# A change to a kernel

A Trainium2 kernel in Tile. Each change is traced through the code before it is run; then its result is given, and at the end why.

## The inputs

From the reference program:

~~~python
D_MODEL = 1024
BATCH = 1
SEQ = 1024
DEPTH = 1
DEC_BATCH = 8
DEC_SEQ = 8
PAST_LEN = 8192
PAGE_SIZE = 128
D_MIX = D_MODEL
D_CONV = D_MIX // 2
CONV_GROUPS = 8
CONV_W = 31
D_V = D_MIX - D_CONV
GLA_HEADS = 4
D_K = D_V // 2
HEAD_K = D_K // GLA_HEADS
HEAD_V = D_V // GLA_HEADS
GATE_RANK = 16
GATE_NORM = 16.0
CHUNK = 64
EPS = 1e-6
SPLITS_SIZES = (D_CONV, D_CONV, D_CONV, D_K, D_K, D_V, D_V, GATE_RANK)
D_IN = sum(SPLITS_SIZES)
SPLIT_POINTS = tuple(int(s) for s in np.cumsum(SPLITS_SIZES)[:-1])
kernel_name = "hymba_conformer_conv_gla_decoder_step"
_first_inputs = setup_inputs
_narrow_inputs = setup_inputs
_drawn_inputs = setup_inputs
def setup_inputs(seed: int = 0) -> dict:
    key = jax.random.key(seed)
    ks = jax.random.split(key, 20)
    f = jnp.float32
    nrm = lambda k_, shp, s: jax.random.normal(k_, shp, f) * s
    return {
        "x_prompt": nrm(ks[0], (BATCH, SEQ, D_MODEL), 1.0),
        "x_sample": nrm(ks[1], (DEC_BATCH, DEC_SEQ, D_MODEL), 1.0),
        "cache_conv": nrm(ks[2], (DEPTH, DEC_BATCH, CONV_W - 1, D_CONV), 0.5),
        "state_gla": nrm(ks[3], (DEPTH, DEC_BATCH, GLA_HEADS, HEAD_K, HEAD_V), 0.5),
        "norm_g": 1.0 + nrm(ks[4], (DEPTH, D_MODEL), 0.02),
        "w_in": nrm(ks[5], (DEPTH, D_MODEL, D_IN), D_MODEL ** -0.5),
        "w_alpha": nrm(ks[6], (DEPTH, GATE_RANK, D_K), GATE_RANK ** -0.5),
        "b_alpha": nrm(ks[7], (DEPTH, D_K), 0.1),
        "conv_w": nrm(ks[8], (DEPTH, CONV_W, D_CONV), CONV_W ** -0.5),
        "conv_b": nrm(ks[9], (DEPTH, D_CONV), 0.02),
        "cn_g": 1.0 + nrm(ks[10], (DEPTH, D_CONV), 0.02),
        "cn_b": nrm(ks[11], (DEPTH, D_CONV), 0.02),
        "w_pw": nrm(ks[12], (DEPTH, D_CONV, D_CONV), D_CONV ** -0.5),
        "b_pw": nrm(ks[13], (DEPTH, D_CONV), 0.02),
        "gla_g": 1.0 + nrm(ks[14], (DEPTH, HEAD_V), 0.02),
        "w_out": nrm(ks[15], (DEPTH, D_MIX, D_MODEL), D_MIX ** -0.5),
        "final_g": 1.0 + nrm(ks[16], (D_MODEL,), 0.02),
    }
def setup_inputs(seed=0):
    import zlib
    import numpy as np
    out = dict(_first_inputs(seed))
    spreads = {}
    factors = {'conv_b': 5.859, 'cn_g': 8.0, 'cn_b': 8.0, 'b_pw': 7.462, 'gla_g': 7.493, 'final_g': 2.863}
    for name, (base, spread) in spreads.items():
        noise = np.random.default_rng([zlib.crc32(name.encode()), seed]).standard_normal(out[name].shape)
        drawn = base * np.exp(spread * noise) if base else spread * noise
        out[name] = __import__('jax').numpy.asarray(drawn.astype(out[name].dtype))
    for name, factor in factors.items():
        out[name] = (out[name] * factor).astype(out[name].dtype)
    return out
def setup_inputs(seed=0):
    out = dict(_narrow_inputs(seed))
    wider = {'cn_g': 5.33, 'cn_b': 5.04, 'b_pw': 4.15, 'gla_g': 4.18, 'final_g': 3.23}
    for name, times in wider.items():
        mean = out[name].mean()
        out[name] = (mean + times * (out[name] - mean)).astype(out[name].dtype)
    return out
def setup_inputs(seed=0):
    import zlib
    import numpy as np
    out = dict(_drawn_inputs(seed))
    spreads = {}
    factors = {}
    for name, (base, spread) in spreads.items():
        noise = np.random.default_rng([zlib.crc32(name.encode()), seed]).standard_normal(out[name].shape)
        drawn = base * np.exp(spread * noise) if base else spread * noise
        out[name] = __import__('jax').numpy.asarray(drawn.astype(out[name].dtype))
    for name, factor in factors.items():
        out[name] = (out[name] * factor).astype(out[name].dtype)
    return out
~~~

## The kernel

This version passes the check below. Parts that the changes do not touch are left out, as marked.

~~~python
from contextlib import ExitStack
import numpy as np
import concourse.bass as bass
from concourse import mybir
F32 = mybir.dt.float32
F32R = mybir.dt.float32r
U32 = mybir.dt.uint32
AF = mybir.ActivationFunctionType
ALU = mybir.AluOpType
PSUM = bass.MemoryType.PSUM
P = 128
DM = 1024
KT = 8
SEQ = 1024
NB = 8
LB = 8
NTOK = SEQ + NB * LB
NTT = 9
CW = 31
CHUNKS = [(0, 384), (384, 384), (768, 320)]
CT = 4
EPS = 1e-6
GN = 1.0 / 16.0
C_NG, C_BA, C_CW, C_CB, C_CG, C_CBT, C_BP, C_GG, C_EPS, NPAR = 0, 8, 10, 134, 138, 142, 146, 150, 151, 152
K_ID, K_J, K_BLK, K_1H, K_1D, K_MP, K_MS, K_RST, NCST = 0, 128, 256, 384, 512, 640, 768, 832, 832 + 704
E_A, E_GL, E_ZC, E_Q, E_K, E_V, E_ZG, E_LR = 0, 512, 1024, 1536, 1792, 2048, 2560, 3072
MT_ORDER = []
for _i in range(4):
    MT_ORDER += [("gl", _i), ("a", _i)]
MT_ORDER += [("q", 0), ("k", 0), ("q", 1), ("k", 1)]
MT_ORDER += [("zc", _i) for _i in range(4)] + [("zg", _i) for _i in range(4)]
MT_COL = {"a": E_A, "gl": E_GL, "zc": E_ZC, "q": E_Q, "k": E_K, "zg": E_ZG}
# ... lines 33 to 72 stand in the diff
        unit = ctx.enter_context(tc.tile_pool(name="unit", bufs=NUNIT))
        wst = ctx.enter_context(tc.tile_pool(name="wst", bufs=2))
        wl = ctx.enter_context(tc.tile_pool(name="wl", bufs=NW))
# ... lines 76 to 93 stand in the diff
        one_h = cst[:, K_1H:K_1H + P]
        one_d = cst[:, K_1D:K_1D + P]
        mask_p = cst[:, K_MP:K_MP + P].bitcast(U32)
        mask_s = cst[0:64, K_MS:K_MS + 64].bitcast(U32)
        def reset(c):
            return cst[:, K_RST:K_RST + 384] if c < 2 else cst[:, K_RST + 384:K_RST + 704]
# ... lines 100 to 115 stand in the diff
        def x_load(c):
# ... lines 117 to 123 stand in the diff
            acc = None
            ms = pt(f"ms{c}")
            if c == 0:
                for k in range(KT):
                    sq = un(f"sq{c}_{k}")
                    act(sq[:, :n], xs[(c, k)][:, :n], AF.Square)
                    mm(ms[:, :n], one_d, sq[:, :n], k == 0, k == KT - 1)
            else:
                for k in range(KT):
                    sq = un(f"sq{c}_{k}")
                    act(sq[:, :n], xs[(c, k)][:, :n], AF.Square)
                    if acc is None:
                        acc = sq
                    else:
                        tt(acc[:, :n], acc[:, :n], sq[:, :n], ALU.add)
                mm(ms[:, :n], one_d, acc[:, :n], True, True)
            rs = un(f"rs{c}")
            act(rs[:, :n], ms[:, :n], AF.Ln, bias=eps)
            act(rs[:, :n], rs[:, :n], AF.Exp, scale=-0.5)
            for k in range(KT):
                xk = xs[(c, k)]
                stt(xk[:, :n], xk[:, :n], pc(C_NG + k), rs[:, :n], ALU.mult, ALU.mult)
# ... lines 146 to 155 stand in the diff
        def wtile(kind, i):
            return [load_split(f"{kind}{i}_{h}", A["w_in"][mt[(kind, i)]][:, 4 * h:4 * h + 4, :], 4, P)
                    for h in range(2)]
        def proj_chunk(name, w, c):
            t0, n = CHUNKS[c]
            ps = pt(f"p_{name}_{c}")
            for k in range(KT):
                hi, lo = w[k // 4]
                r_h, r_l = hh[k][c][:, :n], hl[k][c][:, :n]
                mm(ps[:, :n], hi[:, k % 4, :], r_h, k == 0, False)
                mm(ps[:, :n], hi[:, k % 4, :], r_l, False, False)
                mm(ps[:, :n], lo[:, k % 4, :], r_h, False, k == KT - 1)
            return ps[:, :n]
        cv = {}
        u_p = {}
        conv_ops = []
        def conv_start(ct):
            u, us = u_p[ct], u_s[ct]
            def tap(j):
# ... lines 175 to 194 stand in the diff
            pg = proj_chunk(f"gl{ct}", w, c)
            sig[(ct, c)] = s = un(f"sig{ct}_{c}")
            act(s[:, :n], pg, AF.Sigmoid)
        def a_chunk(ct, w, c):
# ... lines 199 to 216 stand in the diff
        def v_weights(p):
            cols = 272 if p == 0 else 256
            return cols, [load_split(f"v{p}{i}", A[f"wv{p}"][i], 2, cols) for i in range(4)]
        def v_tile(p, w, tk):
            cols, w = w
            rows = P if tk < 8 else 64
            c = min(tk // 3, 2)
            off = tk * P - CHUNKS[c][0]
# ... lines 225 to 231 stand in the diff
                vt[p][8] = v = v_s[p]
            ps = pt(f"pv{p}_{tk}")
            o = ps[:rows, :cols]
            for k in range(KT):
                hi, lo = w[k // 2]
                mm(o, hh[k][c][:, ts_], hi[:, k % 2, :], k == 0, False)
                mm(o, hh[k][c][:, ts_], lo[:, k % 2, :], False, False)
                mm(o, hl[k][c][:, ts_], hi[:, k % 2, :], False, k == KT - 1)
# ... lines 240 to 246 stand in the diff
                for a in range(2):
                    tt(sv[:rows, a, 32:48].bitcast(F32R), src, sv[:rows, a, 0:16], ALU.subtract)
# ... lines 249 to 255 stand in the diff
        gx = {}
        def gates(p, c):
            t0, n = CHUNKS[c]
            pg = pt(f"pg{p}_{c}")
            mm(pg[:, :n], was[:, p * P:(p + 1) * P], lrT[c][:, :n], True, True)
            b = pc(C_BA + p)
# ... lines 262 to 295 stand in the diff
        def q_chunk(p, w, c):
            ep, em, eE, eB, bl = gx[(p, c)]
            n = CHUNKS[c][1]
            ps = proj_chunk(f"q{p}", w, c)
            stt(ep[:, :n], ps, 0.125, ep[:, :n], ALU.mult, ALU.mult)
            stt(eB[:, :n], ps, 0.125, eB[:, :n], ALU.mult, ALU.mult)
        def k_chunk(p, w, c):
            ep, em, eE, eB, bl = gx[(p, c)]
            n = CHUNKS[c][1]
            ps = proj_chunk(f"k{p}", w, c)
            tt(em[:, :n], ps, em[:, :n], ALU.mult)
            tt(eE[:, :n], ps, eE[:, :n], ALU.mult)
        def gla_tile(p, tk):
# ... lines 309 to 311 left out
            qm, km, kd, qd, bl = gx[(p, c)]
            v = vslice(p, tk)
            if tk == 0:
                for j in range(2):
                    o_t[2 * p + j] = bt(f"o{2 * p + j}")
            ph = [pt(f"ph{p}_{tk}_{j}") for j in range(2)]
            for j in range(2):
                r = slice(64 * j, 64 * j + 64)
# ... lines 320 to 329 stand in the diff
                if tk > 0:
                    mm(ph[j][:, P:2 * P], St[p][r, :], qd[r, s], True, False)
                mm(ph[j][:, P:2 * P], v[:, j * P:(j + 1) * P], at[j], tk == 0, True)
            pS = pt(f"pS{p}_{tk}")
# ... lines 334 to 353 stand in the diff
            qm, km, kd, qd, bl = gx[(p, 2)]
            v = v_s[p]
            S0 = S0s[p]
            ph = [pt(f"phs{p}_{j}") for j in range(2)]
            at = [at_s[2 * p + j] for j in range(2)]
            for j in range(2):
# ... lines 360 to 369 stand in the diff
                mm(ph[j][:, P:P + 64], v[:, j * P:(j + 1) * P], at[j], True, False)
                for b in range(NB):
                    mm(ph[j][:, P + b * LB:P + (b + 1) * LB], S0[r, b, :],
# ... lines 373 to 383 stand in the diff
                    r = slice(64 * j, 64 * j + 64)
# ... lines 385 to 392 stand in the diff
        def o_norm(h, c):
            t0, n = CHUNKS[c]
            o = o_t[h][:, t0:t0 + n]
            sq = un(f"osq{h}_{c}")
            act(sq[:, :n], o, AF.Square)
            ps = pt(f"on{h}_{c}")
            mm(ps[:, :n], one_h, sq[:, :n], True, True)
            rstd(sq, ps, n)
            stt(o, o, pc(C_GG), sq[:, :n], ALU.mult, ALU.mult)
        def conv_norm(ct, c):
            t0, n = CHUNKS[c]
            x = cv[ct][:, t0:t0 + n]
            pj = pt(f"pj{c}_{ct}")
            mm(pj[:, :n], Jm, x, True, True)
            sq = un(f"csq{c}_{ct}")
            act(sq[:, :n], pj[:, :n], AF.Square)
            pv = pt(f"pvar{c}_{ct}")
            mm(pv[:, :n], blk, sq[:, :n], True, True)
            rstd(sq, pv, n)
            tt(x, pj[:, :n], sq[:, :n], ALU.mult)
        zc = [None] * 4
        mh, ml = {}, {}
        def zc_chunk(i, w, c):
            t0, n = CHUNKS[c]
            if c == 0:
                zc[i] = bt(f"zc{i}")
            ps = proj_chunk(f"zc{i}", w, c)
            act(zc[i][:, t0:t0 + n], ps, AF.Copy)
        def mix_tiles(e_, c):
            if e_ in MIX_BIG:
                if c == 0:
                    mh[e_], ml[e_] = bt(f"mh{e_}", F32R), bt(f"ml{e_}", F32R)
                t0, n = CHUNKS[c]
                return mh[e_][:, t0:t0 + n], ml[e_][:, t0:t0 + n]
            n = CHUNKS[c][1]
            mh[(e_, c)], ml[(e_, c)] = un(f"mh{e_}_{c}", F32R), un(f"ml{e_}_{c}", F32R)
            return mh[(e_, c)][:, :n], ml[(e_, c)][:, :n]
        def mix(e_, c, ts_):
            t0 = CHUNKS[c][0]
            if e_ in MIX_BIG:
                ss_ = slice(t0 + ts_.start, t0 + ts_.stop)
                return mh[e_][:, ss_], ml[e_][:, ss_]
            return mh[(e_, c)][:, ts_], ml[(e_, c)][:, ts_]
        def zg_chunk(i, w, c):
            t0, n = CHUNKS[c]
            ps = proj_chunk(f"zg{i}", w, c)
            z = un(f"zg{i}_{c}")
            act(z[:, :n], ps, AF.Silu)
# ... lines 441 to 458 stand in the diff
                for c in range(3):
                    gl_chunk(ct, wg, c)
                    conv_tick(3)
                for c in range(3):
                    a_chunk(ct, wa_, c)
                    conv_tick(3)
            else:
                for c in range(3):
# ... lines 467 to 473 stand in the diff
        tt(was[64:128, :], was_f[64:128, 0:256], was_h[64:128, 0:256].bitcast(F32), ALU.subtract)
        fill = []
        def run_fill(n):
            for _ in range(min(n, len(fill))):
                fill.pop(0)()
        wv = v_weights(0)
        wq, wk = None, None
        for tk in range(NTT):
# ... lines 482 to 544 left out
        wpw = [load_split(f"pw{i}", A["w_pw"][i], 4, P) for i in range(4)]
        for c, (t0, n) in enumerate(CHUNKS):
            ch, cl = [], []
            for ct in range(4):
                x = cv[ct][:, t0:t0 + n]
                act(x, x, AF.Silu, bias=pc(C_CBT + ct), scale=pc(C_CG + ct))
                a, b = un(f"ch{c}_{ct}", F32R), un(f"cl{c}_{ct}", F32R)
                split(a[:, :n], b[:, :n], x)
                ch.append(a)
                cl.append(b)
            for e_ in range(4):
                ps = pt(f"pw{c}_{e_}")
                hi, lo = wpw[e_]
                for k in range(4):
                    mm(ps[:, :n], hi[:, k, :], ch[k][:, :n], k == 0, False)
                    mm(ps[:, :n], hi[:, k, :], cl[k][:, :n], False, False)
                    mm(ps[:, :n], lo[:, k, :], ch[k][:, :n], False, k == 3)
                z = zc[e_][:, t0:t0 + n]
                stt(z, ps[:, :n], pc(C_BP + e_), z, ALU.add, ALU.mult)
                hi, lo = mix_tiles(e_, c)
                split(hi, lo, z)
        SPL = [(0, 384), (384, 384), (768, 256)]
# ... lines 567 to 593 stand in the diff
            off = tk * P - CHUNKS[c][0]
            ts_ = slice(off, off + rows)
# ... lines 596 to 605 stand in the diff
                    m_h, m_l = mix(e_, c, ts_)
                    w_h, w_l = wo[(e_, s_)]
                    mm(ps[:rows, :n], m_h, w_h, i == 0, False)
                    mm(ps[:rows, :n], m_h, w_l, False, False)
                    mm(ps[:rows, :n], m_l, w_h, False, i == 7)
                y = xr[s_]
                tt(y, ps[:rows, :n], y, ALU.add)
                act(ps[:rows, :n], y, AF.Square, accum=ss[:rows, s_:s_ + 1])
            tt(ss[:rows, 3:4], ss[:rows, 0:1], ss[:rows, 1:2], ALU.add)
            tt(ss[:rows, 3:4], ss[:rows, 3:4], ss[:rows, 2:3], ALU.add)
            act(ss[:rows, 4:5], ss[:rows, 3:4], AF.Ln, scale=1.0 / DM, bias=eps[:rows])
# ... lines 617 to 623 stand in the diff
    f = {k: np.asarray(v) for k, v in inputs.items()}
    c = np.ascontiguousarray
    x = np.concatenate([f["x_prompt"].reshape(SEQ, DM), f["x_sample"].reshape(NB * LB, DM)], 0)
    w = f["w_in"][0].reshape(KT, P, -1)
    wi = np.stack([w[:, :, MT_COL[k] + P * i:MT_COL[k] + P * i + P].transpose(1, 0, 2) for k, i in MT_ORDER])
    def vcols(p):
        blocks = [w[:, :, E_V + 256 * p:E_V + 256 * p + 256]]
        if p == 0:
            blocks.append(w[:, :, E_LR:E_LR + 16])
        a = np.concatenate(blocks, 2)
        return c(a.reshape(4, 2, P, -1).transpose(0, 2, 1, 3))
    def cols(v):
        return v.reshape(-1, P).T
    par = np.zeros((P, NPAR), np.float32)
    par[:, C_NG:C_NG + 8] = cols(f["norm_g"][0])
    par[:, C_BA:C_BA + 2] = cols(f["b_alpha"][0])
    par[:, C_CW:C_CW + 4 * CW] = f["conv_w"][0].T.reshape(CT, P, CW).transpose(1, 0, 2).reshape(P, CT * CW)
    par[:, C_CB:C_CB + 4] = cols(f["conv_b"][0])
    par[:, C_CG:C_CG + 4] = cols(f["cn_g"][0])
    par[:, C_CBT:C_CBT + 4] = cols(f["cn_b"][0])
    par[:, C_BP:C_BP + 4] = cols(f["b_pw"][0])
    par[:, C_GG:C_GG + 1] = cols(f["gla_g"][0])
    par[:, C_EPS] = EPS
    wa = np.zeros((4, 32, 256), np.float32)
    wa[:, :16] = f["w_alpha"][0][None]
    cst = np.zeros((P, NCST), np.float32)
    i = np.arange(P)
    same = (i[:, None] // 64 == i[None, :] // 64).astype(np.float32) / 64
    cst[:, K_ID:K_ID + P] = np.eye(P)
    cst[:, K_J:K_J + P] = np.eye(P) - same
    cst[:, K_BLK:K_BLK + P] = same
    cst[:, K_1H:K_1H + P] = 1.0 / P
    cst[:, K_1D:K_1D + P] = 1.0 / DM
    cst[:, K_MP:K_MP + P] = i[:, None] <= i[None, :]
# ... lines 658 to 664 left out
    bm = (j[:, None] // LB == np.arange(NB)[None]).astype(np.float32)
# ... lines 666 to 682 left out
def kernel(**inputs):
# ... lines 684 to 688 left out
    A = {k: nc.dram_tensor(f"in_{k}", v.shape, mybir.dt.from_np(v.dtype), kind="ExternalInput").ap()
         for k, v in arrays.items()}
    O = {k: nc.dram_tensor(f"out_{k}", s, F32, kind="ExternalOutput").ap() for k, s in _OUTS.items()}
# ... lines 692 to 695 left out
~~~

## The check

Each version is built for the chip and then run in the instruction-level simulator with its race detector on. The run must end, and the outputs must be finite and agree with the reference within bounds. A version can fail by a data race, a semaphore race, a deadlock, NaN or inf, wrong values, a read of memory that it has not written, or a refusal by the build. The simulator fills memory that was never written with NaN and refuses most reads of bytes that still belong to an earlier tile. Tile gives a tile its slot at its first write; tiles of one tag take their slots in the order in which the code first writes them, while other ready work may be reordered; a deadlock over slots is found when the kernel is built.

## Change 1, to the kernel above

~~~diff
--- before.py
+++ after.py
@@ -33,40 +33,248 @@
 NBIG, NUNIT, NW = 14, 64, 6
 MIX_BIG = (5, 6, 7)
 WO_BIG = (1, 2, 3)
+class Tile_:
+    def __init__(self, pool, tag, shape, dt, name):
+        self.pool, self.tag, self.shape, self.dt, self.name = pool, tag, list(shape), dt, name
+        self.real, self.acc, self.left, self.first = None, [], 0, None
+    def resolve(self):
+        if self.real is None:
+            self.real = self.pool.tile(self.shape, self.dt, name=self.name, tag=self.tag)
+        return self.real
+class View:
+    def __init__(self, tile, steps, part, idx):
+        self.tile, self.steps, self.part, self.idx = tile, steps, part, idx
+    @staticmethod
+    def of(tile):
+        n = int(np.prod(tile.shape[1:]))
+        return View(tile, (), (0, tile.shape[0]), np.arange(n).reshape(tile.shape[1:]))
+    def __getitem__(self, key):
+        key = key if isinstance(key, tuple) else (key,)
+        p = key[0]
+        part = (self.part[0] + (p.start or 0), self.part[0] + p.stop if p.stop is not None else self.part[1])
+        return View(self.tile, self.steps + (("get", key),), part, self.idx[key[1:]])
+    def bitcast(self, dt):
+        return View(self.tile, self.steps + (("bitcast", dt),), self.part, self.idx)
+    def split(self, t):
+        return View(self.tile, self.steps + (("split", t),), self.part, self.idx.reshape(-1, t))
+    def bcast(self, shape):
+        return View(self.tile, self.steps + (("bcast", list(shape)),), self.part,
+                    np.broadcast_to(self.idx, shape[1:]))
+    @property
+    def n(self):
+        return int(self.idx.size)
+    def region(self):
+        return self.part[0], self.part[1], int(self.idx.min()), int(self.idx.max()) + 1
+    def ap(self):
+        a = self.tile.resolve()
+        for kind, arg in self.steps:
+            if kind == "get":
+                a = a[arg]
+            elif kind == "bitcast":
+                a = a.bitcast(arg)
+            elif kind == "split":
+                a = a.rearrange("p (a t) -> p a t", t=arg)
+            else:
+                a = a.to_broadcast(arg)
+        return a
+class Op:
+    __slots__ = ("eng", "fn", "cost", "table", "prio", "seq", "deps", "users", "wait", "ready", "tiles",
+                 "allocs", "start", "end", "bytes")
+class Program:
+    def __init__(self, slots, reserve):
+        self.ops, self.slots, self.reserve = [], slots, reserve
+        self.low = False
+        self.chain = None
+    def add(self, eng, fn, outs, ins, cost, table=None, nbytes=0):
+        o = Op()
+        o.eng, o.fn, o.cost, o.table, o.bytes = eng, fn, cost, table, nbytes
+        o.seq = len(self.ops)
+        o.prio = o.seq + (1 << 20 if self.low else 0)
+        o.deps, o.users, o.tiles, o.allocs = set(), [], set(), []
+        for views, wr in ((ins, False), (outs, True)):
+            for v in views:
+                if not isinstance(v, View):
+                    continue
+                r = v.region()
+                for (q, w, other) in v.tile.acc:
+                    if (wr or w) and other is not o and q[0] < r[1] and r[0] < q[1] and q[2] < r[3] and r[2] < q[3]:
+                        o.deps.add(other)
+                if wr:
+                    v.tile.acc = [x for x in v.tile.acc
+                                  if not (r[0] <= x[0][0] and x[0][1] <= r[1] and r[2] <= x[0][2] and x[0][3] <= r[3])]
+                v.tile.acc.append((r, wr, o))
+                if v.tile not in o.tiles:
+                    o.tiles.add(v.tile)
+                    v.tile.left += 1
+                if v.tile.first is None:
+                    v.tile.first = o
+                    o.allocs.append(v.tile)
+        if table is not None:
+            if self.chain is not None:
+                o.deps.add(self.chain)
+            self.chain = o
+        self.ops.append(o)
+        return o
+    def schedule(self):
+        import heapq
+        from bisect import bisect_left, insort
+        LAT = {"PE": 200, "DVE": 140, "ACT": 200, "POOL": 150, "SP": 900}
+        IN = {"PE": 150, "DVE": 0, "ACT": 0, "POOL": 0, "SP": 50}
+        free_at = {t: [0.0] * n for t, n in self.slots.items()}
+        pend = {t: [] for t in self.slots}
+        for o in self.ops:
+            o.wait = len(o.deps)
+            o.ready = 0.0
+            for d in o.deps:
+                d.users.append(o)
+            for t in o.allocs:
+                if t.tag in pend:
+                    pend[t.tag].append(o.seq)
+        avail = {e: [] for e in LAT}
+        t_free = {e: 0.0 for e in LAT}
+        events = [(0.0, e) for e in LAT]
+        heapq.heapify(events)
+        for o in self.ops:
+            if o.wait == 0:
+                avail[o.eng].append(o)
+        table = [None]
+        tile_end = {}
+        dma = [0.0, 0.0]
+        done = []
+        def can_alloc(o, t):
+            need = {}
+            for tl in o.allocs:
+                if tl.tag in free_at:
+                    need[tl.tag] = need.get(tl.tag, 0) + 1
+            for tag, n in need.items():
+                have = sum(1 for f in free_at[tag] if f <= t)
+                before = min(bisect_left(pend[tag], o.seq), self.reserve.get(tag, 1 << 30))
+                if have < n + before and not (have >= n and pend[tag][0] == o.seq):
+                    return False
+            return True
+        def cross(d, o):
+            if d.eng == o.eng:
+                return {"PE": 0, "SP": 0}.get(o.eng, 60) if d.eng != "SP" else 900
+            return LAT[d.eng] + IN[o.eng]
+        while events:
+            t, e = heapq.heappop(events)
+            if t < t_free[e]:
+                continue
+            best = None
+            nxt = None
+            for o in avail[e]:
+                if o.ready <= t:
+                    if (best is None or o.prio < best.prio) and can_alloc(o, t):
+                        best = o
+                elif nxt is None or o.ready < nxt:
+                    nxt = o.ready
+            if best is None:
+                if nxt is not None:
+                    heapq.heappush(events, (nxt, e))
+                continue
+            o = best
+            avail[e].remove(o)
+            o.start = t
+            cost = o.cost
+            if o.table is not None and table[0] != o.table:
+                table[0] = o.table
+                cost += 1300
+            if e == "SP":
+                t_free[e] = t + 60
+                dma[0] = max(dma[0], t) + 450
+                dma[1] = max(dma[1], dma[0] + 650) + o.bytes / 360.0
+                o.end = dma[1]
+            else:
+                o.end = t + cost
+                t_free[e] = o.end
+            done.append(o)
+            for tl in o.allocs:
+                if tl.tag in free_at:
+                    k = min(range(len(free_at[tl.tag])), key=lambda i: free_at[tl.tag][i])
+                    free_at[tl.tag][k] = float("inf")
+                    del pend[tl.tag][bisect_left(pend[tl.tag], o.seq)]
+                    for e2 in LAT:
+                        heapq.heappush(events, (max(t, t_free[e2]), e2))
+            for tl in o.tiles:
+                tl.left -= 1
+                tile_end[tl] = max(tile_end.get(tl, 0.0), o.end + LAT[e])
+                if tl.left == 0 and tl.tag in free_at:
+                    k = free_at[tl.tag].index(float("inf"))
+                    free_at[tl.tag][k] = tile_end[tl]
+                    for e2 in LAT:
+                        heapq.heappush(events, (max(tile_end[tl], t_free[e2]), e2))
+            for u in o.users:
+                u.ready = max(u.ready, o.end + cross(o, u))
+                u.wait -= 1
+                if u.wait == 0:
+                    avail[u.eng].append(u)
+                    heapq.heappush(events, (max(u.ready, t_free[u.eng]), u.eng))
+            heapq.heappush(events, (t_free[e], e))
+        if len(done) != len(self.ops):
+            stuck = [(x.seq, x.eng, [a.name for a in x.allocs]) for e in avail for x in avail[e]][:12]
+            raise RuntimeError(f"schedule stuck: {len(done)} of {len(self.ops)}: {stuck}")
+        self.makespan = max(o.end for o in self.ops)
+        return sorted(self.ops, key=lambda o: (o.start, o.seq))
+    def issue(self, preload):
+        table = None
+        for o in self.schedule():
+            if o.table is not None and o.table != table:
+                table = o.table
+                preload(table)
+            o.fn()
 def build(tc, A, O):
     nc = tc.nc
     ctx = ExitStack()
     V, S, G, T = nc.vector, nc.scalar, nc.gpsimd, nc.tensor
-    last_tab = [None]
-    table = [None]
-    order = mybir.DependencyInfo(mybir.DependencyClass.NoSync, mybir.DependencyReason.DATA)
-    def chain(i):
-        if last_tab[0] is not None:
-            tc.add_manual_dep(i.ins, last_tab[0].name, order, reason="table order")
-        last_tab[0] = i.ins
+    prog = Program({"big": NBIG-1, "unit": NUNIT, "wst": 2, "wl": NW, "wh": NW, "ps": 8, "kT": 2, "S": 3,
+                    "ss": 2, "bl0": 2, "bl1": 2, "bl2": 2},
+                   {"ps": 3, "unit": 6, "big": 2})
     TABLES = {AF.Exp: "natural_log_exp_and_others", AF.Ln: "natural_log_exp_and_others",
               AF.Sigmoid: "sigmoid_and_others", AF.Silu: "silu_and_others"}
+    def R(v):
+        return v.ap() if isinstance(v, View) else v
     def act(out, in_, func, bias=None, scale=None, accum=None):
-        kw = {}
-        if bias is not None:
-            kw["bias"] = bias
-        if scale is not None:
-            kw["scale"] = scale
-        if accum is not None:
-            kw["accum_out"] = accum
-        if func in TABLES and table[0] != TABLES[func]:
-            table[0] = TABLES[func]
-            chain(S.preload_act_table_set(table[0]))
-        i = S.activation(out, in_, func, **kw)
-        if func in TABLES:
-            chain(i)
-        return i
+        def fn():
+            kw = {}
+            if bias is not None:
+                kw["bias"] = R(bias)
+            if scale is not None:
+                kw["scale"] = R(scale)
+            if accum is not None:
+                kw["accum_out"] = R(accum)
+            S.activation(R(out), R(in_), func, **kw)
+        extra = 93 * (isinstance(bias, View) + isinstance(scale, View)) + 90 * (accum is not None)
+        prog.add("ACT", fn, [out, accum], [in_, bias, scale], out.n / 1.2 + 93 + extra, TABLES.get(func))
     def stt(out, a, s, b, op0, op1):
-        return V.scalar_tensor_tensor(out, a, s, b, op0, op1)
+        prog.add("DVE", lambda: V.scalar_tensor_tensor(R(out), R(a), R(s), R(b), op0, op1), [out], [a, s, b],
+                 out.n / 0.96 + 67 + 62 * isinstance(s, View))
     def tt(out, a, b, op):
-        return V.tensor_tensor(out, a, b, op)
+        prog.add("DVE", lambda: V.tensor_tensor(R(out), R(a), R(b), op), [out], [a, b], out.n / 0.96 + 67)
+    def ts(out, a, s1, s2, op0, op1):
+        prog.add("DVE", lambda: V.tensor_scalar(R(out), R(a), R(s1), R(s2), op0, op1), [out], [a, s1, s2],
+                 out.n / 0.96 + 130)
+    def scan(out, a, b):
+        prog.add("DVE", lambda: V.tensor_tensor_scan(R(out), R(a), R(b), 0.0, ALU.mult, ALU.add), [out], [a, b],
+                 out.n / 0.96 + 67)
+    def vcopy(out, a):
+        prog.add("DVE", lambda: V.tensor_copy(R(out), R(a)), [out], [a], out.n / 0.96 + 67)
+    def select(out, m, a):
+        prog.add("DVE", lambda: V.copy_predicated(R(out), R(m), R(a)), [out], [out, m, a], out.n / 0.96 + 67)
+    def zero(out):
+        prog.add("POOL", lambda: G.memset(R(out), 0.0), [out], [], out.n * 1.04 + 40)
+    def dma(out, in_):
+        v = out if isinstance(out, View) else in_
+        prog.add("SP", lambda: nc.sync.dma_start(R(out), R(in_)), [out], [in_], 0,
+                 nbytes=v.n * 4 * (v.part[1] - v.part[0]))
     def mm(ps, lhsT, rhs, start, stop):
-        return T.matmul(ps, lhsT, rhs, start=start, stop=stop, skip_group_check=True)
+        n, m = rhs.n, lhsT.n
+        c = max(n / 2.4 + 2.5, m / 1.2) if R_DT(rhs) else 2 * max(n / 1.2 + 2.5, m / 1.2)
+        prog.add("PE", lambda: T.matmul(R(ps), R(lhsT), R(rhs), start=start, stop=stop, skip_group_check=True),
+                 [ps], [lhsT, rhs], c)
+    def R_DT(v):
+        return v.tile.dt == F32R
+    def transpose(out, in_, idn):
+        prog.add("PE", lambda: T.transpose(R(out), R(in_), R(idn)), [out], [in_, idn], 109)
     with ctx:
         fixed = ctx.enter_context(tc.tile_pool(name="fixed", bufs=1))
         big = ctx.enter_context(tc.tile_pool(name="big", bufs=NBIG))
@@ -76,18 +284,20 @@
         wh = ctx.enter_context(tc.tile_pool(name="wh", bufs=NW))
         sm = ctx.enter_context(tc.tile_pool(name="sm", bufs=2))
         psp = ctx.enter_context(tc.tile_pool(name="psp", bufs=8, space=PSUM))
+        def VT(pool, tag, shape, dt, name):
+            return View.of(Tile_(pool, tag, shape, dt, name))
         def bt(name, dt=F32):
-            return big.tile([P, NTOK], dt, name=name, tag="big")
+            return VT(big, "big", [P, NTOK], dt, name)
         def un(name, dt=F32):
-            return unit.tile([P, 384], dt, name=name, tag="unit")
+            return VT(unit, "unit", [P, 384], dt, name)
         def pt(name):
-            return psp.tile([P, 512], F32, name=name, tag="ps")
+            return VT(psp, "ps", [P, 512], F32, name)
         def split(hi, lo, src):
             act(hi, src, AF.Copy)
             tt(lo, src, hi.bitcast(F32), ALU.subtract)
-        par = fixed.tile([P, NPAR], F32, name="par")
-        cst = fixed.tile([P, NCST], F32, name="cst")
-        was = fixed.tile([P, 256], F32R, name="was")
+        par = VT(fixed, "par", [P, NPAR], F32, "par")
+        cst = VT(fixed, "cst", [P, NCST], F32, "cst")
+        was = VT(fixed, "was", [P, 256], F32R, "was")
         ident = cst[:, K_ID:K_ID + P]
         Jm = cst[:, K_J:K_J + P]
         blk = cst[:, K_BLK:K_BLK + P]
@@ -100,16 +310,16 @@
         def pc(i, n=1):
             return par[:, i:i + n]
         eps = pc(C_EPS)
-        at_p = [fixed.tile([P, P], F32, name=f"at{i}") for i in range(4)]
-        at_s = [fixed.tile([P, 64], F32, name=f"ats{i}") for i in range(4)]
-        lrst = [fixed.tile([P, P], F32, name=f"lrst{i}") for i in range(2)]
-        u_s = [fixed.tile([P, NB, CW - 1 + LB], F32, name=f"us{i}") for i in range(CT)]
-        v_s = [fixed.tile([P, 256], F32, name=f"vs{i}") for i in range(2)]
-        bm = fixed.tile([64, NB], F32, name="bm")
+        at_p = [VT(fixed, f"at{i}", [P, P], F32, f"at{i}") for i in range(4)]
+        at_s = [VT(fixed, f"ats{i}", [P, 64], F32, f"ats{i}") for i in range(4)]
+        lrst = [VT(fixed, f"lrst{i}", [P, P], F32, f"lrst{i}") for i in range(2)]
+        u_s = [VT(fixed, f"us{i}", [P, NB, CW - 1 + LB], F32, f"us{i}") for i in range(CT)]
+        v_s = [VT(fixed, f"vs{i}", [P, 256], F32, f"vs{i}") for i in range(2)]
+        bm = VT(fixed, "bm", [64, NB], F32, "bm")
         for t_ in at_p + at_s + lrst:
-            G.memset(t_, 0.0)
+            zero(t_)
         for t_ in v_s:
-            G.memset(t_[64:128, :], 0.0)
+            zero(t_[64:128, :])
         hh = [[None] * 3 for _ in range(KT)]
         hl = [[None] * 3 for _ in range(KT)]
         xs = {}
@@ -117,7 +327,7 @@
             t0, n = CHUNKS[c]
             for k in range(KT):
                 xk = un(f"x{c}_{k}")
-                nc.sync.dma_start(xk[:, :n], A["xT"][:, k, t0:t0 + n])
+                dma(xk[:, :n], A["xT"][:, k, t0:t0 + n])
                 xs[(c, k)] = xk
         def rms_chunk(c):
             t0, n = CHUNKS[c]
@@ -146,10 +356,10 @@
                 hh[k][c], hl[k][c] = un(f"hh{k}_{c}", F32R), un(f"hl{k}_{c}", F32R)
                 split(hh[k][c][:, :n], hl[k][c][:, :n], xk[:, :n])
         def load_split(name, src, k, m):
-            st = wst.tile([P, k, m], F32, name=f"s_{name}", tag="wst")
-            hi = wh.tile([P, k, m], F32R, name=f"h_{name}", tag="wh")
-            lo = wl.tile([P, k, m], F32R, name=f"l_{name}", tag="wl")
-            nc.sync.dma_start(st, src)
+            st = VT(wst, "wst", [P, k, m], F32, f"s_{name}")
+            hi = VT(wh, "wh", [P, k, m], F32R, f"h_{name}")
+            lo = VT(wl, "wl", [P, k, m], F32R, f"l_{name}")
+            dma(st, src)
             split(hi, lo, st)
             return hi, lo
         mt = {m: i for i, m in enumerate(MT_ORDER)}
@@ -175,20 +385,22 @@
                 if j == 0:
                     cv[ct] = bt(f"cv{ct}")
                 cvt = cv[ct]
-                cs = cvt[:, SEQ:NTOK].rearrange("p (b t) -> p b t", b=NB)
+                cs = cvt[:, SEQ:NTOK].split(LB)
                 w = pc(C_CW + ct * CW + j)
                 if j == 0:
-                    V.tensor_scalar(cvt[:, :SEQ], u[:, 0:SEQ], w, pc(C_CB + ct), ALU.mult, ALU.add)
-                    V.tensor_scalar(cs, us[:, :, 0:LB], w, pc(C_CB + ct), ALU.mult, ALU.add)
+                    ts(cvt[:, :SEQ], u[:, 0:SEQ], w, pc(C_CB + ct), ALU.mult, ALU.add)
+                    ts(cs, us[:, :, 0:LB], w, pc(C_CB + ct), ALU.mult, ALU.add)
                 else:
                     stt(cvt[:, :SEQ], u[:, j:j + SEQ], w, cvt[:, :SEQ], ALU.mult, ALU.add)
                     stt(cs, us[:, :, j:j + LB], w, cs, ALU.mult, ALU.add)
             for j in range(CW):
                 conv_ops.append((tap, j))
         def conv_tick(n):
+            prog.low = True
             for _ in range(min(n, len(conv_ops))):
                 f, j = conv_ops.pop(0)
                 f(j)
+            prog.low = False
         sig = {}
         def gl_chunk(ct, w, c):
             n = CHUNKS[c][1]
@@ -199,18 +411,18 @@
             t0, n = CHUNKS[c]
             us, s = u_s[ct], sig[(ct, c)]
             if c == 0:
-                u_p[ct] = big.tile([P, CW - 1 + SEQ], F32, name=f"u{ct}", tag="big")
-                G.memset(u_p[ct][:, 0:CW - 1], 0.0)
+                u_p[ct] = VT(big, "big", [P, CW - 1 + SEQ], F32, f"u{ct}")
+                zero(u_p[ct][:, 0:CW - 1])
             u = u_p[ct]
             pa = proj_chunk(f"a{ct}", w, c)
             m = min(n, SEQ - t0)
             tt(u[:, CW - 1 + t0:CW - 1 + t0 + m], pa[:, :m], s[:, :m], ALU.mult)
             if m < n:
-                tt(us[:, :, CW - 1:], pa[:, m:n].rearrange("p (b t) -> p b t", b=NB),
-                   s[:, m:n].rearrange("p (b t) -> p b t", b=NB), ALU.mult)
+                tt(us[:, :, CW - 1:], pa[:, m:n].split(LB),
+                   s[:, m:n].split(LB), ALU.mult)
             if c == 2:
-                nc.sync.dma_start(O["conv_p"][:, ct], u[:, SEQ:SEQ + CW - 1])
-                nc.sync.dma_start(O["conv_s"][:, ct], us[:, :, LB:])
+                dma(O["conv_p"][:, ct], u[:, SEQ:SEQ + CW - 1])
+                dma(O["conv_s"][:, ct], us[:, :, LB:])
                 conv_start(ct)
         vt = [[None] * NTT, [None] * NTT]
         lrT = [None] * 3
@@ -225,7 +437,7 @@
             ts_ = slice(off, off + rows)
             if tk < 8:
                 if tk % 4 == 0:
-                    vt[p][tk] = big.tile([P, 4, 256], F32, name=f"v{p}_{tk}", tag="big")
+                    vt[p][tk] = VT(big, "big", [P, 4, 256], F32, f"v{p}_{tk}")
                 vt[p][tk] = v = vt[p][tk - tk % 4] if tk % 4 else vt[p][tk]
                 v = v[:, tk % 4, :]
             else:
@@ -240,7 +452,7 @@
             act(v[:rows], ps[:rows, 0:256], AF.Copy)
             if cols > 256:
                 st = lrst[tk % 2]
-                sv = st.rearrange("p (a b) -> p a b", a=2)
+                sv = st.split(64)
                 src = ps[:rows, 256:272]
                 for a in range(2):
                     act(sv[:rows, a, 0:16].bitcast(F32R), src, AF.Copy)
@@ -249,7 +461,7 @@
                 if off == 0:
                     lrT[c] = un(f"lrT{c}", F32R)
                 tp = pt(f"lrtp{tk}")
-                T.transpose(tp[:, :rows], st[:rows, :], ident[:rows, :rows])
+                transpose(tp[:, :rows], st[:rows, :], ident[:rows, :rows])
                 act(lrT[c][:, ts_], tp[:, :rows], AF.Copy)
         def vslice(p, tk):
             return vt[p][tk][:, tk % 4, :] if tk < 8 else v_s[p]
@@ -262,34 +474,34 @@
             e = un(f"ge{p}_{c}")
             g = un(f"g{p}_{c}")
             act(e[:, :n], pg[:, :n], AF.Abs, bias=b)
-            V.tensor_scalar(g[:, :n], pg[:, :n], b, 0.0, ALU.add, ALU.min)
+            ts(g[:, :n], pg[:, :n], b, 0.0, ALU.add, ALU.min)
             act(e[:, :n], e[:, :n], AF.Exp, scale=-1.0)
             act(e[:, :n], e[:, :n], AF.Ln, bias=1.0)
             tt(g[:, :n], g[:, :n], e[:, :n], ALU.subtract)
             B = un(f"B{p}_{c}")
-            V.tensor_tensor_scan(B[:, :n], reset(c), g[:, :n], 0.0, ALU.mult, ALU.add)
+            scan(B[:, :n], reset(c), g[:, :n])
             D, E = e, g
             np_ = 3 if c < 2 else 2
             m = np_ * P
-            B3 = B[:, :m].rearrange("p (a t) -> p a t", t=P)
-            D3 = D[:, :m].rearrange("p (a t) -> p a t", t=P)
-            E3 = E[:, :m].rearrange("p (a t) -> p a t", t=P)
-            tt(D3, B3, B3[:, :, 63:64].to_broadcast([P, np_, P]), ALU.subtract)
-            tt(E3, B3[:, :, 127:128].to_broadcast([P, np_, P]), B3, ALU.subtract)
+            B3 = B[:, :m].split(P)
+            D3 = D[:, :m].split(P)
+            E3 = E[:, :m].split(P)
+            tt(D3, B3, B3[:, :, 63:64].bcast([P, np_, P]), ALU.subtract)
+            tt(E3, B3[:, :, 127:128].bcast([P, np_, P]), B3, ALU.subtract)
             if c == 2:
-                V.tensor_copy(D[:, m:n], B[:, m:n])
-                Bs = B[:, m:n].rearrange("p (a t) -> p a t", t=LB)
-                Es = E[:, m:n].rearrange("p (a t) -> p a t", t=LB)
-                tt(Es, Bs[:, :, LB - 1:LB].to_broadcast([P, NB, LB]), Bs, ALU.subtract)
+                vcopy(D[:, m:n], B[:, m:n])
+                Bs = B[:, m:n].split(LB)
+                Es = E[:, m:n].split(LB)
+                tt(Es, Bs[:, :, LB - 1:LB].bcast([P, NB, LB]), Bs, ALU.subtract)
             ep = un(f"ep{p}_{c}")
             act(ep[:, :n], D[:, :n], AF.Exp, scale=GN)
             act(B[:, :n], B[:, :n], AF.Exp, scale=GN)
             act(D[:, :n], D[:, :n], AF.Exp, scale=-GN)
             act(E[:, :n], E[:, :n], AF.Exp, scale=GN)
-            bl = sm.tile([P, 12], F32, name=f"bl{p}_{c}", tag=f"bl{c}")
-            S.activation(bl[:, 0:np_], B3[:, :, 127], AF.Copy)
+            bl = VT(sm, f"bl{c}", [P, 12], F32, f"bl{p}_{c}")
+            act(bl[:, 0:np_], B3[:, :, 127], AF.Copy)
             if c == 2:
-                S.activation(bl[:, 4:12], Bs[:, :, LB - 1], AF.Copy)
+                act(bl[:, 4:12], Bs[:, :, LB - 1], AF.Copy)
             gx[(p, c)] = (ep, D, E, B, bl)
         St = [None, None]
         o_t = [None] * 4
@@ -320,10 +532,10 @@
                 mm(ph[j][:, 0:P], km[r, s], qm[r, s], True, True)
             at = [at_p[2 * (tk % 2) + j] for j in range(2)]
             for j in range(2):
-                V.copy_predicated(at[j], mask_p, ph[j][:, 0:P])
+                select(at[j], mask_p, ph[j][:, 0:P])
             pk = pt(f"pk{p}_{tk}")
-            T.transpose(pk[:, 0:P], kd[:, s], ident)
-            kT = sm.tile([P, P], F32, name=f"kT{p}_{tk}", tag="kT")
+            transpose(pk[:, 0:P], kd[:, s], ident)
+            kT = VT(sm, "kT", [P, P], F32, f"kT{p}_{tk}")
             act(kT, pk[:, 0:P], AF.Copy)
             for j in range(2):
                 r = slice(64 * j, 64 * j + 64)
@@ -334,20 +546,20 @@
             for j in range(2):
                 r = slice(64 * j, 64 * j + 64)
                 mm(pS[r, 0:P], kT[:, r], v[:, j * P:(j + 1) * P], True, True)
-            Sn = sm.tile([P, P], F32, name=f"S{p}_{tk}", tag="S")
+            Sn = VT(sm, "S", [P, P], F32, f"S{p}_{tk}")
             if tk == 0:
-                V.tensor_copy(Sn, pS[:, 0:P])
+                vcopy(Sn, pS[:, 0:P])
             else:
                 stt(Sn, St[p], bl[:, tk % 3:tk % 3 + 1], pS[:, 0:P], ALU.mult, ALU.add)
             St[p] = Sn
             for j in range(2):
                 act(o_t[2 * p + j][:, tk * P:(tk + 1) * P], ph[j][:, P:2 * P], AF.Copy)
             if tk == 7:
-                nc.sync.dma_start(O["gla_p"][:, p], Sn)
+                dma(O["gla_p"][:, p], Sn)
         S0s = {}
         def s0_load(p):
-            S0s[p] = big.tile([P, NB, P], F32, name=f"S0_{p}", tag="big")
-            nc.sync.dma_start(S0s[p], A["S0"][:, p])
+            S0s[p] = VT(big, "big", [P, NB, P], F32, f"S0_{p}")
+            dma(S0s[p], A["S0"][:, p])
         def gla_sample(p):
             n0 = 256
             s = slice(n0, n0 + 64)
@@ -360,10 +572,10 @@
                 r = slice(64 * j, 64 * j + 64)
                 mm(ph[j][0:64, 0:64], km[r, s], qm[r, s], True, True)
             for j in range(2):
-                V.copy_predicated(at[j][0:64, :], mask_s, ph[j][0:64, 0:64])
+                select(at[j][0:64, :], mask_s, ph[j][0:64, 0:64])
             pk = pt(f"pks{p}")
-            T.transpose(pk[0:64, 0:P], kd[:, s], ident)
-            kT = sm.tile([64, P], F32, name=f"kTs{p}", tag="kT")
+            transpose(pk[0:64, 0:P], kd[:, s], ident)
+            kT = VT(sm, "kT", [64, P], F32, f"kTs{p}")
             act(kT, pk[0:64, 0:P], AF.Copy)
             for j in range(2):
                 r = slice(64 * j, 64 * j + 64)
@@ -373,11 +585,11 @@
                        qd[r, n0 + b * LB:n0 + (b + 1) * LB], False, True)
             for j in range(2):
                 act(o_t[2 * p + j][:, SEQ:NTOK], ph[j][:, P:P + 64], AF.Copy)
-            kms = big.tile([64, NB, P], F32, name=f"km{p}", tag="big")
-            G.memset(kms, 0.0)
+            kms = VT(big, "big", [64, NB, P], F32, f"km{p}")
+            zero(kms)
             for b in range(NB):
-                V.copy_predicated(kms[:, b, :], bm[:, b:b + 1].bitcast(U32).to_broadcast([64, P]), kT)
-            tt(S0, S0, bl[:, 4:12].rearrange("p (b o) -> p b o", o=1).to_broadcast([P, NB, P]), ALU.mult)
+                select(kms[:, b, :], bm[:, b:b + 1].bitcast(U32).bcast([64, P]), kT)
+            tt(S0, S0, bl[:, 4:12].split(1).bcast([P, NB, P]), ALU.mult)
             for hb in range(2):
                 pS = pt(f"pSs{p}_{hb}")
                 for j in range(2):
@@ -385,8 +597,8 @@
                     for b in range(4):
                         mm(pS[r, b * P:(b + 1) * P], kms[:, hb * 4 + b, r], v[0:64, j * P:(j + 1) * P], True, True)
                 sl = S0[:, hb * 4:(hb + 1) * 4, :]
-                tt(sl, sl, pS.rearrange("p (b d) -> p b d", d=P), ALU.add)
-            nc.sync.dma_start(O["gla_s"][:, p], S0)
+                tt(sl, sl, pS.split(P), ALU.add)
+            dma(O["gla_s"][:, p], S0)
         def rstd(sq, ps, n):
             act(sq[:, :n], ps[:, :n], AF.Ln, bias=eps)
             act(sq[:, :n], sq[:, :n], AF.Exp, scale=-0.5)
@@ -441,18 +653,18 @@
             tt(z[:, :n], o_t[i][:, t0:t0 + n], z[:, :n], ALU.mult)
             hi, lo = mix_tiles(4 + i, c)
             split(hi, lo, z[:, :n])
-        nc.sync.dma_start(par, A["par"])
+        dma(par, A["par"])
         x_load(0)
-        nc.sync.dma_start(cst, A["cst"])
+        dma(cst, A["cst"])
         wg, wa_ = wtile("gl", 0), wtile("a", 0)
         x_load(1)
         rms_chunk(0)
         x_load(2)
         rms_chunk(1)
         rms_chunk(2)
-        nc.sync.dma_start(bm, A["bm"])
+        dma(bm, A["bm"])
         for ct in range(CT):
-            nc.sync.dma_start(u_s[ct][:, :, 0:CW - 1], A["cc"][:, ct])
+            dma(u_s[ct][:, :, 0:CW - 1], A["cc"][:, ct])
         for ct in range(CT):
             if ct > 0:
                 wg, wa_ = wtile("gl", ct), wtile("a", ct)
@@ -467,7 +679,7 @@
                     gl_chunk(ct, wg, c)
                     a_chunk(ct, wa_, c)
         was_f = un("was_f")
-        nc.sync.dma_start(was_f[:, 0:256], A["wa"])
+        dma(was_f[:, 0:256], A["wa"])
         was_h = un("was_h", F32R)
         act(was_h[:, 0:256], was_f[:, 0:256], AF.Copy)
         act(was[0:64, :], was_f[0:64, 0:256], AF.Copy)
@@ -567,27 +779,27 @@
         wo = {}
         def wo_load(e_):
             if e_ in WO_BIG:
-                hi = big.tile([P, DM], F32R, name=f"woh{e_}", tag="big")
-                lo = big.tile([P, DM], F32R, name=f"wol{e_}", tag="big")
+                hi = VT(big, "big", [P, DM], F32R, f"woh{e_}")
+                lo = VT(big, "big", [P, DM], F32R, f"wol{e_}")
                 for h in range(2):
                     hs = slice(512 * h, 512 * h + 512)
-                    st = wst.tile([P, 512], F32, name=f"s_wo{e_}_{h}", tag="wst")
-                    nc.sync.dma_start(st, A["w_out"][e_][:, hs])
+                    st = VT(wst, "wst", [P, 512], F32, f"s_wo{e_}_{h}")
+                    dma(st, A["w_out"][e_][:, hs])
                     split(hi[:, hs], lo[:, hs], st)
                 for s_, (c0, n) in enumerate(SPL):
                     wo[(e_, s_)] = hi[:, c0:c0 + n], lo[:, c0:c0 + n]
             else:
                 for s_, (c0, n) in enumerate(SPL):
-                    st = wst.tile([P, 384], F32, name=f"s_wo{e_}_{s_}", tag="wst")
-                    nc.sync.dma_start(st[:, :n], A["w_out"][e_][:, c0:c0 + n])
+                    st = VT(wst, "wst", [P, 384], F32, f"s_wo{e_}_{s_}")
+                    dma(st[:, :n], A["w_out"][e_][:, c0:c0 + n])
                     hi, lo = un(f"woh{e_}_{s_}", F32R), un(f"wol{e_}_{s_}", F32R)
                     split(hi[:, :n], lo[:, :n], st[:, :n])
                     wo[(e_, s_)] = hi[:, :n], lo[:, :n]
         E_ORDER = [4, 5, 6, 7, 0, 1, 2, 3]
         for e_ in E_ORDER:
             wo_load(e_)
-        fg = big.tile([P, DM], F32, name="fg", tag="big")
-        nc.sync.dma_start(fg, A["fg"])
+        fg = VT(big, "big", [P, DM], F32, "fg")
+        dma(fg, A["fg"])
         for tk in range(NTT):
             rows = P if tk < 8 else 64
             c = min(tk // 3, 2)
@@ -596,10 +808,10 @@
             tr = slice(tk * P, tk * P + rows)
             xr = []
             for s_, (c0, n) in enumerate(SPL):
-                xt_ = (wh, wl)[tk % 2].tile([P, 384], F32, name=f"xr{tk}_{s_}", tag=("wh", "wl")[tk % 2])
-                nc.sync.dma_start(xt_[:rows, :n], A["x"][tr, c0:c0 + n])
+                xt_ = VT((wh, wl)[tk % 2], ("wh", "wl")[tk % 2], [P, 384], F32, f"xr{tk}_{s_}")
+                dma(xt_[:rows, :n], A["x"][tr, c0:c0 + n])
                 xr.append(xt_[:rows, :n])
-            ss = sm.tile([P, 6], F32, name=f"ss{tk}", tag="ss")
+            ss = VT(sm, "ss", [P, 6], F32, f"ss{tk}")
             for s_, (c0, n) in enumerate(SPL):
                 ps = pt(f"py{tk}_{s_}")
                 for i, e_ in enumerate(E_ORDER):
@@ -617,7 +829,9 @@
             act(ss[:rows, 4:5], ss[:rows, 4:5], AF.Exp, scale=-0.5)
             for s_, (c0, n) in enumerate(SPL):
                 stt(xr[s_], xr[s_], ss[:rows, 4:5], fg[:rows, c0:c0 + n], ALU.mult, ALU.mult)
-                nc.sync.dma_start(O["y"][tr, c0:c0 + n], xr[s_])
+                dma(O["y"][tr, c0:c0 + n], xr[s_])
+        with tc.manual_schedule():
+            prog.issue(S.preload_act_table_set)
 _OUTS = {"y": (NTOK, DM), "conv_p": (P, CT, CW - 1), "conv_s": (P, CT, NB, CW - 1),
          "gla_p": (P, 2, P), "gla_s": (P, 2, NB, P)}
 def prep(inputs):
~~~

### Trace

**Step 1, hunks in order.**
- `Tile_`, `View`: lazy tiles. `resolve()` calls `pool.tile` at first issue.
- `Op`, `Program`: record every instruction, derive `deps` from bounding boxes, list-schedule with modelled slots, sort by `(o.start, o.seq)`.
- `build`: `prog = Program({"big": NBIG-1, "unit": NUNIT, ..., "ps": 8, "kT": 2, "S": 3, ...}, {"ps": 3, "unit": 6, "big": 2})`. The helpers become recorders. The manual table dependencies become `chain` plus `preload`.
- Pool and fixed tiles: `bt`, `un`, `pt`, par, cst, was, at, lrst, u_s, v_s, bm become views.
- Loads, conv, gates, GLA, output: `rearrange` becomes `split`, `to_broadcast` becomes `bcast`, DMAs become `dma`; conv taps get low priority.
- End: `with tc.manual_schedule(): prog.issue(...)`.

**Step 2, views.** Are shapes and indices right? `cvt[:, SEQ:NTOK].split(LB)` has 64 elements, giving (8, 8), as before. `pS.split(P)` gives (4, 128). `bl[:, 4:12].split(1).bcast([P, NB, P])` goes from (8, 1) to (8, 128). `bm[:, b:b + 1]...bcast([64, P])` goes from (1,) to (128,). `B3[:, :, 127]` has 3 or 2 columns, matching `bl[:, 0:np_]`. `v[:rows]` gives `idx[()]`, which is legal. Operands, engines and memories stay as they were. `ap()` replays the same steps on the real tile. Shapes hold.

**Step 3, closures.** Does a lambda capture a loop variable? Each helper closes over its own parameters, and each call has its own frame. `St[p]` and `sig[...]` are evaluated when the call is recorded. No late binding.

**Step 4, data dependencies.** Is a hazard lost when `v.tile.acc` is pruned? Only accesses contained in the new write's box are dropped. `(wr or w) and other is not o` with overlap has already made each a dependency, so order remains transitive. `select` lists `out` as input as well, so the zeroed `at` is read after `zero`. For `us`, the cache DMA spans columns 0..296 and the new write spans 30..304; they overlap, so they are ordered. Sorting by start keeps producers first: ready is at least `d.end`, and every end exceeds its start. RAW, WAR and WAW order survives in the issue list.

**Step 5, tables.** `chain` keeps all Exp, Ln, Sigmoid and Silu calls in program order, and `issue` preloads on a change. Copy, Square and Abs are free, as they were. This closes.

**Step 6, PSUM bits.** In `gla_tile`, `mm(ph[j][:, 0:P], km..., True, True)` and `mm(ph[j][:, P:2 * P], St[p]..., True, False)` have disjoint boxes, so no dependency joins them. The Trainium skill's PSUM page says a first matmul clears the bits of the whole bank over the quadrants written. If the state matmul went first, the 0:P matmul would clear its bits, and `at`'s matmul (flag `tk == 0`, False) would overwrite rather than add. Can the state matmul be ready first? `qd` is finished by `q_chunk`, `km` by `k_chunk`. At tile 3, S(2) and qd of chunk 1 could be ready while km waits for DVE. Priority favours 0:P only once it is ready and its PSUM allocation is granted. The calling order of `q_chunk`, `k_chunk` and `gla_tile` is in left-out lines. This is a possible fault, not a certain one.

**Step 7, slot allocation against the first op.** `o.allocs` is attached to the first recorded accessor. Must later accessors of the tile follow it? Only if their boxes overlap. For `pS`, j=0 writes partitions 0..63 and carries the allocation; j=1 writes 64..127, has an empty `allocs`, and does not depend on j=0. If `can_alloc` refuses j=0 (for example 2 banks free with 2 earlier `ps` allocations pending: 2 < 1 + 2), j=1 passes and `resolve()` creates the tile. Tile then gives a bank which the model still counts free. "ps" is modelled as 8 and the pool has 8, so there is no margin. `pSs` has the same shape with eight disjoint matmuls. In "big", `woh`, `zc`, `mh`, `v` and `cv` also have independent parts, but 13 modelled against 14 real leaves one spare.

**Step 8, tag S.** `sm` is `tile_pool(name="sm", bufs=2)`, and `VT(sm, "S", ...)` passes no other count, so the pool has 2 slots while the model has 3. Can three be live? S(tk-2) is live until both state matmuls of tile tk-1 are issued. The S recurrence on DVE takes 262 ns plus 60. With S(tk-2) ending at 0 and both pS ready, S(tk-1) starts at 60 and S(tk) at 382. The state matmuls are ready at 290; with 218 ns each, j=1 starts at 508. So S(tk) can precede the last reader of S(tk-2) in the list, which the model allows with its third slot. In the normal rhythm PE spends about 1.8 µs per tile, so S steps come far apart and two slots suffice; a DVE held by a 1.1 µs conv tap narrows that. A second case: S(p=1,0) may be granted with two modelled slots free and one earlier pending. Then S(p0,6) and S(p1,0) hold both real slots, and S(p0,7), which reads S(p0,6), has none. Whether tiles of p=1 come that close is in left-out lines.

**Step 9, consequence.** The issue list is fixed, so a first write that finds no slot may wait for a release by readers listed behind it. If those readers stand behind it on its engine, or need its result, there is a cycle, found at build.

**Step 10, remaining places.** `kT` 2, `ss` 2, `bl` 2, `wst` 2, `wh`/`wl` 6 and `unit` 64 agree with their pools. Pool sizes are unchanged, so there is no space growth. A stuck model would raise, but the earliest pending allocation needs only `have >= n`, which keeps progress likely. Same-bank access by two engines is left to Tile's tracking, since the real instructions still pass through it.

**Step 11, weighing.** Data order and operands look sound. The weak points are slots: S modelled at 3 against 2 real, and `ps` parts that skip the allocation check with no spare bank. Either could end in a slot cycle at build, before any value is compared. Step 6 would give wrong values, later. All three depend on timing in left-out lines, so a pass stays close to even. The forecast leans narrowly to a slot deadlock.

Verdict before the run: it deadlocks (chance of passing: 48 in 100).

### Result

The version deadlocked.

~~~text
DeadlockException: Deadlock detected!
Tile s_wo4_0_3837 (needed by I-3838, InstDMACopy from kernel.py::267) is waiting for a slot of tag 'wst' of pool 'wst' (bufs=2); all of that tag's slots are held by s_pw2_3734, s_pw3_3752.
Tile ml6_3822 (needed by I-3823, InstTensorTensor from kernel.py::252) is waiting for a slot of tag 'big' of pool 'big' (bufs=14); all of that tag's slots are held by cv0_653, cv1_1184, cv2_2032, cv3_2871, fg_181, mh5_3680, mh6_3814, ml5_3719, o2_2661, o3_2666, zc0_2946, zc1_3123, zc2_3280, zc3_3415.
If the tiles on a line above must be live at the same time, raise bufs= for their tag or give some of them another tag.
  line 906, in kernel: with _tile.TileContext(nc) as tc:
~~~

## Trying a fix

Step 7: later-chunk writes skip `can_alloc`. The message shows 14 live 'big' tiles plus `ml6`, against 13 modelled, so at least two went uncounted, likely `mh6` and `ml6`. 'wst' stalls as a consequence. All accessors should follow `first`; step 8's "S" count must match `sm`.

~~~diff
--- before.py
+++ after.py
@@ -110,4 +110,6 @@
                     v.tile.first = o
                     o.allocs.append(v.tile)
+                elif v.tile.first is not o:
+                    o.deps.add(v.tile.first)
         if table is not None:
             if self.chain is not None:
@@ -227,5 +229,5 @@
     ctx = ExitStack()
     V, S, G, T = nc.vector, nc.scalar, nc.gpsimd, nc.tensor
-    prog = Program({"big": NBIG-1, "unit": NUNIT, "wst": 2, "wl": NW, "wh": NW, "ps": 8, "kT": 2, "S": 3,
+    prog = Program({"big": NBIG-1, "unit": NUNIT, "wst": 2, "wl": NW, "wh": NW, "ps": 8, "kT": 2, "S": 2,
                     "ss": 2, "bl0": 2, "bl1": 2, "bl2": 2},
                    {"ps": 3, "unit": 6, "big": 2})
~~~

Every access now follows the operation that takes the modelled slot, so no tile is created uncounted, and the modelled counts never exceed the pools. The new edges point backwards, so they add no cycle, and they also put the 0:P matmul of step 6 first. The risk is `schedule stuck`: `fg` taken early leaves 12 modelled big slots, and the peaks in left-out lines are unknown. Completion looks likelier than not. Chance of passing: 69 in 100.

The patched version passed the check.

The pass shows that tying every accessor to `v.tile.first`, together with "S": 2, ends the slot cycle; it was not run on a chip. It does not name the uncharged pair, and neither of the two edits was run alone. The patch cures the fault, but gives up an overlap: a ready part now waits for the first recorded op even where another part could have taken the slot. The tries' "likely `mh6` and `ml6`" rests partly on left-out lines.

## Why change 1 failed

The deciding rule comes from the code and the message: unless the pool has a spare slot for it, an issued first write that `can_alloc` has not granted can close a slot cycle, where the holders' remaining accessors stand behind it on its engine or need its result, because Tile gives a tile its real slot at its first issued write, whichever recorded op makes it. Before the change no modelled list stood between the code and Tile: the helpers issued instructions directly, and Tile could reorder other ready work while a first write waited for its slot.

On a chip. The build stops while the instructions are being ordered, so no program exists and nothing reaches a chip.

The trace in hindsight. The outcome was right; the cause was only partly reached. Step 7 found the deciding mechanism, an independent part that skips `can_alloc`, and even listed `mh`. It then set "big" aside: "13 modelled against 14 real leaves one spare". One spare covers one uncharged tile; here at least two were. Step 11 accordingly blamed "S" and `ps`, which the message does not name.

Step 8's "1.1 µs conv tap" is false: 1024 / 0.96 + 67 + 62 is about 1196 ns.

The S mismatch was real, but no result shows that it bit; the patched version sets the modelled count to 2. Step 6's flag order rested on left-out lines; the new dependency puts the 0:P matmul first, and no run showed wrong values from the old order.

To carry over. When a home-made scheduler models pool slots ahead of the real allocator, check that the slot is charged before any accessor of the tile is issued, not only at the first recorded one, wherever parts of a tile are written independently; a spare slot covers only as many uncharged tiles as there are spares.
